# Start of the first input projection: order of activation feeds and matmuls in `pair`

A Trainium2 kernel in Tile, reviewed for correctness before it was run.

## The reference

~~~python
import jax, jax.numpy as jnp
from jax import lax
import numpy as np
D_MODEL = 1024
BATCH = 1
SEQ = 1024
DEPTH = 2
DEC_BATCH = 8
DEC_SEQ = 8
PAST_LEN = 1024
PAGE_SIZE = 128
CONV_DIM = D_MODEL // 2
CONV_WIDTH = 31
SB_HEADS = 8
SB_HEAD_DIM = 64
SB_DIM = SB_HEADS * SB_HEAD_DIM
SB_BIAS_INIT = -6.0
Q_BLOCK = 128
SC_DIM = D_MODEL // 2
SC_WIDTH = 3
POOL_DIM = D_MODEL // 2
POOL_WINDOWS = (2, 4, 8, 16)
POOL_GROUP = POOL_DIM // len(POOL_WINDOWS)
POOL_MAX = max(POOL_WINDOWS)
FFN_DIM = ((-(-8 * D_MODEL // 3) + 255) // 256) * 256
N_EVEN = (DEPTH + 1) // 2
N_ODD = DEPTH // 2
EPS = 1e-6
kernel_name = "hybrid_conformer_stickbreak_shortconv_pool_decode_step"
def rms_norm(x, g):
    xf = x.astype(jnp.float32)
    y = xf * lax.rsqrt(jnp.mean(xf * xf, axis=-1, keepdims=True) + EPS)
    return (y * g.astype(jnp.float32)).astype(x.dtype)
def layer_norm(x, g, b):
    xf = x.astype(jnp.float32)
    mu = jnp.mean(xf, axis=-1, keepdims=True)
    var = jnp.mean(jnp.square(xf - mu), axis=-1, keepdims=True)
    y = (xf - mu) * lax.rsqrt(var + EPS) * g.astype(jnp.float32) + b.astype(jnp.float32)
    return y.astype(x.dtype)
def causal_depthwise_conv(ext, w):
    c = ext.shape[-1]
    return lax.conv_general_dilated(ext, w[:, None, :].astype(ext.dtype), window_strides=(1,), padding='VALID',
                                    dimension_numbers=('NWC', 'WIO', 'NWC'), feature_group_count=c)
def stick_breaking_attention(q, k, v, bias, q_pos, k_pos):
    n, lq, h, dh = q.shape
    qb = min(Q_BLOCK, lq)
    nb = lq // qb
    scale = dh ** -0.5
    qs = q.reshape(n, nb, qb, h, dh).transpose(1, 0, 2, 3, 4)
    ps = q_pos.reshape(nb, qb)
    bias_f = bias.astype(jnp.float32)[None, :, None, None]
    def block(args):
        qblk, pblk = args
        z = jnp.einsum('nqhd,nkhd->nhqk', qblk, k, preferred_element_type=jnp.float32) * scale + bias_f
        mask = k_pos[None, :] < pblk[:, None]
        log_1m = jnp.where(mask, jax.nn.log_sigmoid(-z), 0.0)
        after = lax.cumsum(log_1m, axis=3, reverse=True) - log_1m
        logw = jnp.where(mask, jax.nn.log_sigmoid(z) + after, -jnp.inf)
        wgt = jnp.exp(logw)
        return jnp.einsum('nhqk,nkhd->nqhd', wgt.astype(v.dtype), v)
    out = lax.map(block, (qs, ps))
    return out.transpose(1, 0, 2, 3, 4).reshape(n, lq, h * dh)
def conformer_sb_mixer(hn, conv_prev, k_past, v_past, start, w_in, conv_w, conv_b, ln_g, ln_b, sb_bias, w_out):
    n, L, _ = hn.shape
    proj = hn @ w_in
    a_val, a_gate, q, k, v = jnp.split(
        proj, [CONV_DIM, 2 * CONV_DIM, 2 * CONV_DIM + SB_DIM, 2 * CONV_DIM + 2 * SB_DIM], axis=-1)
    glu = a_val * jax.nn.sigmoid(a_gate)
    ext = jnp.concatenate([conv_prev, glu], axis=1)
    a = causal_depthwise_conv(ext, conv_w) + conv_b
    a = jax.nn.silu(layer_norm(a, ln_g, ln_b))
    new_conv = ext[:, -(CONV_WIDTH - 1):]
    q = q.reshape(n, L, SB_HEADS, SB_HEAD_DIM)
    k = k.reshape(n, L, SB_HEADS, SB_HEAD_DIM)
    v = v.reshape(n, L, SB_HEADS, SB_HEAD_DIM)
    k_all = jnp.concatenate([k_past, k], axis=1)
    v_all = jnp.concatenate([v_past, v], axis=1)
    q_pos = start + jnp.arange(L, dtype=jnp.int32)
    k_pos = jnp.arange(k_all.shape[1], dtype=jnp.int32)
    b = stick_breaking_attention(q, k_all, v_all, sb_bias, q_pos, k_pos)
    out = jnp.concatenate([a, b], axis=-1) @ w_out
    return out, new_conv, k, v
def shortconv_pool_mixer(hn, sc_prev, pool_prev, start, w_in, sc_w, pool_w, pool_scale, w_out):
    n, L, _ = hn.shape
    proj = hn @ w_in
    gb, gc, xv, u = jnp.split(proj, [SC_DIM, 2 * SC_DIM, 3 * SC_DIM], axis=-1)
    ext = jnp.concatenate([sc_prev, gc * xv], axis=1)
    c = gb * causal_depthwise_conv(ext, sc_w)
    new_sc = ext[:, -(SC_WIDTH - 1):]
    p = POOL_MAX - 1
    pext = jnp.concatenate([pool_prev, u], axis=1)
    cs = jnp.pad(jnp.cumsum(pext.astype(jnp.float32), axis=1), ((0, 0), (1, 0), (0, 0)))
    pos = start + jnp.arange(L, dtype=jnp.int32)
    groups = []
    for gi, w in enumerate(POOL_WINDOWS):
        lo, hi = gi * POOL_GROUP, (gi + 1) * POOL_GROUP
        wsum = cs[:, p + 1:p + 1 + L, lo:hi] - cs[:, p + 1 - w:p + 1 - w + L, lo:hi]
        cnt = jnp.minimum(w, pos + 1).astype(jnp.float32)[None, :, None]
        groups.append(wsum / cnt)
    pooled = jnp.concatenate(groups, axis=-1).astype(u.dtype) - u
    pooled = pooled.reshape(n, L, len(POOL_WINDOWS), POOL_GROUP)
    d = jnp.einsum('nlgc,gcd->nlgd', pooled, pool_w).reshape(n, L, POOL_DIM) * pool_scale
    new_pool = pext[:, -p:]
    out = jnp.concatenate([c, d], axis=-1) @ w_out
    return out, new_sc, new_pool
def swiglu(h, w_in, w_out):
    g, u = jnp.split(h @ w_in, 2, axis=-1)
    return (jax.nn.silu(g) * u) @ w_out
def setup_inputs(seed: int = 0) -> dict:
    key = jax.random.key(seed)
    ks = jax.random.split(key, 32)
    n_pages = PAST_LEN // PAGE_SIZE
    n_pool = (5 * DEC_BATCH * n_pages + 3) // 4
    f32 = jnp.float32
    nrm = lambda k, shape, s: (jax.random.normal(k, shape, f32) * s).astype(f32)
    perm = jax.random.permutation(ks[7], n_pool)
    page_table = perm[:DEC_BATCH * n_pages].reshape(DEC_BATCH, n_pages).astype(jnp.int32)
    e_in = 2 * CONV_DIM + 3 * SB_DIM
    o_in = 3 * SC_DIM + POOL_DIM
    return {
        "x_prompt": nrm(ks[0], (BATCH, SEQ, D_MODEL), 1.0),
        "x_sample": nrm(ks[1], (DEC_BATCH, DEC_SEQ, D_MODEL), 1.0),
        "cache_k": nrm(ks[2], (N_EVEN, n_pool, PAGE_SIZE, SB_HEADS, SB_HEAD_DIM), 1.0),
        "cache_v": nrm(ks[3], (N_EVEN, n_pool, PAGE_SIZE, SB_HEADS, SB_HEAD_DIM), 1.0),
        "state_conformer": nrm(ks[4], (N_EVEN, DEC_BATCH, CONV_WIDTH - 1, CONV_DIM), 0.5),
        "state_shortconv": nrm(ks[5], (N_ODD, DEC_BATCH, SC_WIDTH - 1, SC_DIM), 1.0),
        "state_pool": nrm(ks[6], (N_ODD, DEC_BATCH, POOL_MAX - 1, POOL_DIM), 1.0),
        "page_table": page_table,
        "norm_mix_g": 1.0 + nrm(ks[8], (DEPTH, D_MODEL), 0.02),
        "norm_ffn_g": 1.0 + nrm(ks[9], (DEPTH, D_MODEL), 0.02),
        "norm_final_g": 1.0 + nrm(ks[10], (D_MODEL,), 0.02),
        "w_in_even": nrm(ks[11], (N_EVEN, D_MODEL, e_in), D_MODEL ** -0.5),
        "conv_a_w": nrm(ks[12], (N_EVEN, CONV_WIDTH, CONV_DIM), CONV_WIDTH ** -0.5),
        "conv_a_b": nrm(ks[13], (N_EVEN, CONV_DIM), 0.01),
        "ln_a_g": 1.0 + nrm(ks[14], (N_EVEN, CONV_DIM), 0.02),
        "ln_a_b": nrm(ks[15], (N_EVEN, CONV_DIM), 0.01),
        "sb_bias": SB_BIAS_INIT + nrm(ks[24], (N_EVEN, SB_HEADS), 0.5),
        "w_out_even": nrm(ks[16], (N_EVEN, CONV_DIM + SB_DIM, D_MODEL), (CONV_DIM + SB_DIM) ** -0.5),
        "w_in_odd": nrm(ks[17], (N_ODD, D_MODEL, o_in), D_MODEL ** -0.5),
        "conv_c_w": nrm(ks[18], (N_ODD, SC_WIDTH, SC_DIM), SC_WIDTH ** -0.5),
        "pool_w": nrm(ks[19], (N_ODD, len(POOL_WINDOWS), POOL_GROUP, POOL_GROUP), POOL_GROUP ** -0.5),
        "pool_scale": 1.0 + nrm(ks[20], (N_ODD, POOL_DIM), 0.1),
        "w_out_odd": nrm(ks[21], (N_ODD, SC_DIM + POOL_DIM, D_MODEL), (SC_DIM + POOL_DIM) ** -0.5),
        "w_ffn_in": nrm(ks[22], (DEPTH, D_MODEL, 2 * FFN_DIM), D_MODEL ** -0.5),
        "w_ffn_out": nrm(ks[23], (DEPTH, FFN_DIM, D_MODEL), FFN_DIM ** -0.5),
    }
def reference(x_prompt, x_sample, cache_k, cache_v, state_conformer, state_shortconv, state_pool, page_table,
              norm_mix_g, norm_ffn_g, norm_final_g, w_in_even, conv_a_w, conv_a_b, ln_a_g, ln_a_b, sb_bias,
              w_out_even, w_in_odd, conv_c_w, pool_w, pool_scale, w_out_odd, w_ffn_in, w_ffn_out):
    def trunk(x, start, conv_prev, k_past, v_past, sc_prev, pool_prev):
        h = x
        new_conv, new_k, new_v, new_sc, new_pool = [], [], [], [], []
        for layer in range(DEPTH):
            i = layer // 2
            hn = rms_norm(h, norm_mix_g[layer])
            if layer % 2 == 0:
                mix, c_new, k_new, v_new = conformer_sb_mixer(
                    hn, conv_prev(i), k_past(i), v_past(i), start, w_in_even[i], conv_a_w[i], conv_a_b[i],
                    ln_a_g[i], ln_a_b[i], sb_bias[i], w_out_even[i])
                new_conv.append(c_new)
                new_k.append(k_new)
                new_v.append(v_new)
            else:
                mix, s_new, p_new = shortconv_pool_mixer(
                    hn, sc_prev(i), pool_prev(i), start, w_in_odd[i], conv_c_w[i], pool_w[i], pool_scale[i],
                    w_out_odd[i])
                new_sc.append(s_new)
                new_pool.append(p_new)
            h = h + mix
            h = h + swiglu(rms_norm(h, norm_ffn_g[layer]), w_ffn_in[layer], w_ffn_out[layer])
        y = rms_norm(h, norm_final_g)
        return (y, jnp.stack(new_k), jnp.stack(new_v), jnp.stack(new_conv), jnp.stack(new_sc), jnp.stack(new_pool))
    bp, dt = x_prompt.shape[0], x_prompt.dtype
    y_p, k_p, v_p, conv_p, sc_p, pool_p = trunk(
        x_prompt, 0,
        lambda i: jnp.zeros((bp, CONV_WIDTH - 1, CONV_DIM), dt),
        lambda i: jnp.zeros((bp, 0, SB_HEADS, SB_HEAD_DIM), dt),
        lambda i: jnp.zeros((bp, 0, SB_HEADS, SB_HEAD_DIM), dt),
        lambda i: jnp.zeros((bp, SC_WIDTH - 1, SC_DIM), dt),
        lambda i: jnp.zeros((bp, POOL_MAX - 1, POOL_DIM), dt))
    bs = x_sample.shape[0]
    past_len = page_table.shape[1] * cache_k.shape[2]
    gather = lambda cache, i: cache[i][page_table].reshape(bs, past_len, SB_HEADS, SB_HEAD_DIM)
    y_s, k_s, v_s, conv_s, sc_s, pool_s = trunk(
        x_sample, past_len,
        lambda i: state_conformer[i],
        lambda i: gather(cache_k, i),
        lambda i: gather(cache_v, i),
        lambda i: state_shortconv[i],
        lambda i: state_pool[i])
    return (y_p, y_s, k_p, v_p, k_s, v_s, conv_p, conv_s, sc_p, sc_s, pool_p, pool_s)
_drawn_inputs = setup_inputs
def setup_inputs(seed=0):
    import zlib
    import numpy as np
    out = dict(_drawn_inputs(seed))
    spreads = {}
    factors = {'norm_ffn_g': 2.757,
     'norm_final_g': 24.936,
     'conv_a_b': 4.755,
     'ln_a_g': 3.784,
     'ln_a_b': 8.0,
     'sb_bias': 29.592,
     'pool_scale': 4.523,
     'cache_k': 8.0,
     'cache_v': 8.0}
    for name, (base, spread) in spreads.items():
        noise = np.random.default_rng([zlib.crc32(name.encode()), seed]).standard_normal(out[name].shape)
        drawn = base * np.exp(spread * noise) if base else spread * noise
        out[name] = __import__('jax').numpy.asarray(drawn.astype(out[name].dtype))
    for name, factor in factors.items():
        out[name] = (out[name] * factor).astype(out[name].dtype)
    return out
~~~

## The kernel before

This version passed the check below.

Parts that the change does not touch are left out, as marked.

~~~python
from contextlib import ExitStack
import concourse.bass as bass
import concourse.tile as tile
from concourse import mybir
from concourse._compat import with_exitstack
from concourse.masks import make_identity
F = mybir.dt.float32
FR = mybir.dt.float32r
I32 = mybir.dt.int32
AF = mybir.ActivationFunctionType
OP = mybir.AluOpType
PSUM = bass.MemoryType.PSUM
DRAM = bass.MemoryType.DRAM
D = 1024
SEQ = 1024
NS = 64
T = SEQ + NS
KC = D // 128
FFN = 2816
NF = FFN // 128
CW = 31
EPS = 1e-6
EXT = CW - 1 + SEQ
SCW = 8 + CW - 1
# ... lines 25 to 32 left out
HALF = 512
GA = Grp(0, HALF, (0, 1, 512, 0))
GB = Grp(HALF, T, (0, 2, 288, 0))
GT = Grp(0, T, (0, 1, 512, 0), (1, 2, 288, 512))
# ... lines 37 to 40 left out
def trunk_kernel(ctx, tc, x_prompt, x_sample, cache_k, cache_v, state_conformer, state_shortconv, state_pool,
# ... lines 42 to 46 left out
    consts = ctx.enter_context(tc.tile_pool(name="consts", bufs=1))
    wpool = ctx.enter_context(tc.tile_pool(name="wpool", bufs=3))
    hpool = ctx.enter_context(tc.tile_pool(name="hpool", bufs=1))
    dram = ctx.enter_context(tc.tile_pool(name="dram", bufs=1, space=DRAM))
    ctx.enter_context(tc.manual_schedule())
    x1stack = ExitStack()
    x1p = x1stack.enter_context(tc.tile_pool(name="x1b", bufs=1, side="right"))
    x1 = [x1p.tile([128, 2, GB.n], FR, name=f"x1_{c}") for c in range(KC)]
    gstack = ExitStack()
    tmpbox = [gstack.enter_context(tc.tile_pool(name="tmpg", bufs=4, side="right")), 640]
    def tmp():
        return tmpbox[0].tile([128, tmpbox[1]], F, name="tmp")
    ident = consts.tile([128, 128], F, name="ident")
    make_identity(nc, ident)
    ones = consts.tile([128, 128], F, name="ones")
    dve.memset(ones, 1.0)
    eps = consts.tile([128, 1], F, name="eps")
    dve.memset(eps, EPS)
    par = consts.tile([128, 208], F, name="par")
    CONVW, MIXG, FFNG, FING, CONVB, LNG, LNB, SCWT, PSC = 0, 124, 140, 156, 164, 168, 172, 176, 188
    ss = consts.tile([128, 1152], F, name="ss")
    pool.memset(ss, 0.0)
    rr = consts.tile([128, T], F, name="rr")
    rstd = consts.tile([128, 9], F, name="rstd")
    nw = consts.tile([128, 2, 9], F, name="nw")
    hb = hpool.tile([128, KC, T], F, name="hb")
    park = dram.tile([128, KC, T], F, name="park")
# ... lines 74 to 103 left out
    EVEN = [(j, c) for c in range(4) for j in (0, 1, 2, 3)] + [(4, c) for c in range(4)]
# ... lines 105 to 111 left out
    ODD = [(j, c) for c in range(4) for j in (3, 1, 2, 0)]
# ... lines 113 to 121 left out
    def w_load(upto):
        while nxt[0] < min(upto, len(loads)) and nxt[0] - 4 not in stage:
            i = nxt[0]
            src, kt = loads[i]
            stage[i] = wpool.tile([128, 1024], F, name="stage", bufs=4)
# ... lines 127 to 132 left out
    def w_split(upto):
        while nxt[1] < min(upto, len(seq)):
# ... lines 135 to 137 left out
            hl = wpool.tile([128, 2, 1024], FR, name="hl", bufs=3)
# ... lines 139 to 145 left out
            else:
                sg, su = stage.get(a), stage.get(b)
                if r == 0:
                    sums["a"], sums["b"] = (sums["p"].tile([128, n], F, name=f"sum{n}") for n in (1024, 512))
# ... lines 150 to 158 left out
                                     cut(src=(sa[:, lo], sa[:, hi])))]
                    if thin[0]:
                        parts_.extend(todo)
                    else:
                        for f in todo:
                            f()
                else:
                    while parts_:
                        parts_.pop(0)()
                    if r == 2:
                        sums["c"] = sums["p"].tile([128, 512], F, name="sum_c")
                        dve.tensor_tensor(sums["c"], sg[:, hi], sa[:, lo], op=OP.subtract)
                    cut(src=(sb, sg[:, lo]) if r == 1 else (su[:, hi], sg[:, hi]) if r == 2 else (sums["c"],))
                if r == 2:
                    stage.pop(a), stage.pop(b)
                hls[i] = hl.rearrange("p s (f k n) -> p s f k n", f=2, k=4)
            nxt[1] += 1
    wj = [0]
    def w_next(live=0):
        j = wj[0]
        wj[0] += 1
        w_split(j + 3 - live)
        w_load(need(j + 6 - live))
        return hls.pop(j)
    def mm3(g, acc, wh, wl, x, first, last):
        for s, (w, xi) in enumerate(((wh, 0), (wh, 1), (wl, 0))):
            for b, (c0, c1) in enumerate(g.blocks):
                xs, o = (x, 0) if not isinstance(x, tuple) else (x[0], 0) if c0 < x[2] else (x[1], x[2])
                pe.matmul(acc[:, b, :c1 - c0], w, xs[:, xi, c0 - o:c1 - o],
                          start=first and s == 0, stop=last and s == 2)
    def split(dst, src, g=None):
        if g is None:
            act.activation(dst[:, 0], src, AF.Copy)
            dve.tensor_tensor(dst[:, 1], src, f32(dst[:, 0]), op=OP.subtract)
        else:
            act.activation(dst[:, 0], src, AF.Copy, scale=g)
            dve.scalar_tensor_tensor(dst[:, 1], src, g, f32(dst[:, 0]), op0=OP.mult, op1=OP.subtract)
    def add_squares(g, src, first):
        if first:
            act.activation(ss[:, g.cs], src, AF.Square)
            return
        t = tmp()
        act.activation(t[:, :g.n], src, AF.Square)
        pool.tensor_tensor(ss[:, g.cs], ss[:, g.cs], t[:, :g.n], op=OP.add)
    def norm_cols(ps, count, t0, t1):
        m = ps()
        c = slice(t0, t1)
        for t in range(t0, t1):
            pe.matmul(m[:, t:t + 1], ss[:, t * 128:t * 128 + 128], ones[:, 0:1], start=True, stop=True)
        r = rstd[:, c]
        act.activation(r, m[:, c], AF.Sqrt, bias=eps, scale=1.0 / count)
        dve.tensor_scalar(nw[:, 0, c], m[:, c], 1.0 / count, EPS, op0=OP.mult, op1=OP.add)
        dve.reciprocal(r, r)
        dve.tensor_tensor(nw[:, 1, c], r, r, op=OP.mult)
        dve.tensor_tensor(nw[:, 1, c], nw[:, 1, c], nw[:, 0, c], op=OP.mult)
        dve.tensor_scalar(nw[:, 1, c], nw[:, 1, c], -0.5, 1.5, op0=OP.mult, op1=OP.add)
        dve.tensor_tensor(r, r, nw[:, 1, c], op=OP.mult)
    def norm_a(g, ps, count, dg=None):
        norm_cols(ps, count, g.t0, g.t1)
        k = g.t1 - g.t0
        dg = tmp() if dg is None else dg
        dve.tensor_tensor(dg[:, :k * 128].rearrange("p (t n) -> p t n", t=k),
                          ident[:, None, :].to_broadcast([128, k, 128]),
                          rstd[:, g.t0:g.t1, None].to_broadcast([128, k, 128]), op=OP.mult)
        return dg
    def spread(g, ps, src, scale):
        for c0 in range(0, g.n, 512):
            c1 = min(c0 + 512, g.n)
            m = ps()
            pe.matmul(m[:, :c1 - c0], ones, src[:, c0:c1], start=True, stop=True)
            act.activation(rr[:, g.c0 + c0:g.c0 + c1], m[:, :c1 - c0], AF.Copy, scale=scale)
    def norm_b(g, ps, dg):
        spread(g, ps, dg, 1.0)
    def scaled(g, dst, acc):
        for a, d, r in parts(g, acc, dst, rr[:, g.cs]):
            dve.tensor_tensor(d, a, r, op=OP.mult)
    def added(g, dst, acc):
        for a, d in parts(g, acc, dst):
            dve.tensor_tensor(d, a, d, op=OP.add)
    post = []
    late = []
    def flush():
        todo = post + late
        post.clear()
        late.clear()
        for f in todo:
            f()
    K0 = list(range(KC))
    def block(g, a, h, x, ks=K0, mid=None, slot=None):
        for i, k in enumerate(ks):
            if i == 4 and mid:
                mid()
            if slot and i in (2, 4, 6):
                slot()
            mm3(g, a, h[:, 0, k], h[:, 1, k], x[k], k == ks[0], k == ks[-1])
    def pair(g, accs, x, ks, hooks, slot=None, skew=0, early=None):
        st = ((accs(), w_next()), (accs(), w_next(1)))
        for i in range(KC + skew):
            for (a, h), j in zip(st, (i, i - skew)):
                if 0 <= j < KC:
                    k = ks[j]
                    mm3(g, a, h[:, 0, k], h[:, 1, k], x[k], j == 0, j == KC - 1)
            if early and i == KC - 1:
                early(st[0][0])
            if i < skew:
                continue
            for f in hooks.get(k, []):
                f()
            if slot and j < KC - 1:
                slot()
        return st[0][0], st[1][0]
    flow = []
    def bg():
        while flow:
            try:
                next(flow[0])
                return
            except StopIteration:
                flow.pop(0)
    def drain():
        while flow:
            for piece in flow[0]:
                assert piece is not None
            flow.pop(0)
    def run_in(g, accs, x, evacs, hooks, ks=K0, tail=(lambda: None,) * 2):
        a0, a1 = pair(g, accs, x, K0, hooks)
        evacs[0](a0)
        evacs[1](a1)
        for i, e in enumerate(evacs[2:]):
            h = w_next()
            a = accs()
            end = i == len(evacs) - 3
            block(g, a, h, x, ks if end else K0, flush)
            if end:
                tail[0]()
            e(a)
            if end:
                tail[1]()
        flush()
    lowq = []
    def low(n=0):
        while len(lowq) > n:
            lowq.pop(0)()
    def prep(g, x, n, gain, squares=False):
        o, i = x[n][:, :, :g.n], hb[:, n, g.cs]
        act.activation(o[:, 0], i, AF.Copy, scale=gain)
        if squares:
            add_squares(g, i, n == 0)
        lowq.append(lambda: dve.scalar_tensor_tensor(o[:, 1], i, gain, f32(o[:, 0]), op0=OP.mult, op1=OP.subtract))
    def mix_operand(g, x, ks):
        for c in ks:
            split(x[c][:, :, :g.n], hb[:, c, g.cs])
            sp.dma_start(hb[:, c, g.cs], park[:, c, g.cs])
    def run_out(g, accs, x, gcol, ks=K0, slot=lambda: None, then=None):
        then = then or (g, x)
        def fin(n, a):
            added(g, hb[:, n, g.cs], a)
            add_squares(g, hb[:, n, g.cs], n == 0)
        a0, a1 = pair(g, accs, x, ks, {ks[0]: [flush]}, slot)
        fin(0, a0)
        fin(1, a1)
        for n in range(2, 6):
            slot()
            h = w_next()
            a = accs()
            block(g, a, h, x, ks, slot=slot)
            fin(n, a)
        slot()
        a0, a1 = pair(g, accs, x, K0, {k: [lambda k=k: prep(*then, k, pc(gcol + k)), lambda: low(0)]
                                       for k in range(6)}, slot, skew=2, early=lambda a: fin(6, a))
        w_split(wj[0] + 3)
        for n, a in ((6, a0), (7, a1)):
            if n == 7:
                fin(n, a)
            prep(*then, n, pc(gcol + n))
            low(1)
        low()
    def norm_hooks(g, ps, count=D, at=(4, 6)):
        box = {}
        def fa():
            box["d"] = norm_a(g, ps, count)
        return {at[0]: [fa], at[1]: [lambda: norm_b(g, ps, box["d"])]}
    def out_block(g, a, h, i, hh, first=True, last=True):
        for k in range(2):
            mm3(g, a, h[:, 0, k, i * 128:i * 128 + 128], h[:, 1, k, i * 128:i * 128 + 128], hh[:, k],
                first and k == 0, last and k == 1)
    def out_both(g, accs, hh, fin, slot, ready=lambda: None):
        a, h = {}, {}
        for n0 in (0, 4):
            for n, part in ((0, 0), (1, 0), (2, 0), (0, 1), (1, 1), (3, 0), (2, 1), (3, 1)):
                if (n, part) == (0, part):
                    h[part] = w_next(part)
                    if part and n0 == 0:
                        ready()
                if part == 0:
                    a[n] = accs()
                out_block(g, a[n], h[part], n, hh[part], part == 0, part == 1)
                if part:
                    fin(n0 + n, a[n])
                if (n0, part) == (0, 0) and n < 2:
                    flush()
                    if n == 0:
                        continue
                slot()
    def run_ffn(g, accs, ps, hidp, x, last, sig=False, slot=lambda: None, forms=None, plain=NF,
                free=lambda: None, hw=None, both=True):
        G = NF // 2
# ... lines 366 to 384 left out
        def to_hid(f):
            if f // 2 not in hid:
                hid[f // 2] = hidp.tile([128, 2, 2, hw or n], FR, name="hid")[:, :, :, :n]
# ... lines 388 to 411 left out
        def strassen(f):
# ... lines 413 to 430 left out
            G_, U, P = tmp(), tmp(), tmp()
# ... lines 432 to 484 left out
    pt = consts.tile([1, 64], I32, name="pt")
# ... lines 486 to 488 left out
    brow = consts.tile([128, 2], F, name="brow")
    bh = consts.tile([128, 2, 8], F, name="bh")
    late8 = consts.tile([128, 8], F, name="late8")
    early = consts.tile([128, 8], F, name="early")
    sel = consts.tile([128, 64], F, name="sel")
    halo = consts.tile([128, 4, CW - 1], F, name="halo")
    ip = consts.tile([128, 8], I32, name="ip")
    ij = consts.tile([128, 8], I32, name="ij")
    def attention_constants():
        sp.dma_start(pt, page_table.rearrange("b (o n) -> o (b n)", o=1))
        for i in range(2):
            sp.dma_start(brow[64 * i:64 * i + 64, 0:1],
                         bass.AP(tensor=sb_bias.tensor, offset=sb_bias.offset, ap=[[1, 8], [0, 8], [1, 1]]))
        sp.dma_start(bh[:, 0], bass.AP(tensor=sb_bias.tensor, offset=sb_bias.offset, ap=[[0, 128], [1, 8]]))
        dve.tensor_scalar(brow[:, 1:2], brow[:, 0:1], -1.0, None, op0=OP.mult)
        dve.tensor_scalar(bh[:, 1], bh[:, 0], -1.0, None, op0=OP.mult)
        pool.iota(ip, pattern=[[0, 8]], base=0, channel_multiplier=1)
        pool.iota(ij, pattern=[[1, 8]], base=0, channel_multiplier=0)
        dve.tensor_scalar(ip, ip, 7, None, op0=OP.bitwise_and)
        dve.tensor_tensor(late8, ij, ip, op=OP.is_ge)
        dve.tensor_tensor(early, ij, ip, op=OP.is_lt)
        dve.tensor_copy(sel[0:64], ident[0:64, 0:64])
        dve.tensor_copy(sel[64:128], ident[64:128, 64:128])
    astack = ExitStack()
    x1ap = astack.enter_context(tc.tile_pool(name="x1a", bufs=1, side="right"))
    x1a = [x1ap.tile([128, 2, GA.n], FR, name=f"x1a_{c}") for c in range(KC)]
    pstack = ExitStack()
    mp = pstack.enter_context(tc.tile_pool(name="mp", bufs=2, space=PSUM))
    accstack = ExitStack()
    accbox = {}
    def acc_pool(g, bufs):
        accstack.close()
        accbox["p"] = accstack.enter_context(tc.tile_pool(name=f"acc{g.c0}_{g.n}", bufs=bufs, space=PSUM))
        accbox["g"] = g
    def accs():
        return accbox["p"].tile([128, len(accbox["g"].blocks), 512], F, name="acc")
    def ms():
        return mp.tile([128, 512], F, name="m")
    acc_pool(GA, 3)
    kstack = ExitStack()
    kp_ = kstack.enter_context(tc.tile_pool(name="kpool", bufs=1))
    kall = kp_.tile([128, 4, T], F, name="kall")
    qall = hb[:, 4:8]
    aall = hb[:, 0:4]
    ststack = ExitStack()
    st = ststack.enter_context(tc.tile_pool(name="start", bufs=1, side="right"))
    pr1 = st.tile([128, 128], F, name="pr1")
    pr2 = st.tile([128, 128], F, name="pr2")
    xt = {}
    def load_x(hf, t, c0=0, c1=512):
        c = slice(hf * 512 + c0, hf * 512 + c1)
        if c0 == 0:
            xt[hf, t] = st.tile([128, D // 2], F, name="xt", bufs=10)
        if t < 8:
            sp.dma_start(xt[hf, t][:, c0:c1], x_prompt[0, t * 128:t * 128 + 128, c])
        else:
            sp.dma_start(xt[hf, t][:64], x_sample.rearrange("b q c -> (b q) c")[:, c])
    act.activation(eps, eps, AF.Copy)
    act.dma_start(pr2[0:16], norm_mix_g.rearrange("l (c p) -> (l c) p", p=128))
    for t in range(4):
        load_x(0, t, 0, 128)
    w_load(2)
    for t in range(4):
        load_x(0, t, 128, 512)
    for t in range(4):
        load_x(1, t)
    w_load(3)
    for src, c0, n in ((norm_ffn_g.rearrange("l (c p) -> (l c) p", p=128), FFNG, 16),
                       (norm_final_g.rearrange("(c p) -> c p", p=128), FING, 8),
                       (conv_a_b.rearrange("l (c p) -> (l c) p", p=128), CONVB, 4),
                       (ln_a_g.rearrange("l (c p) -> (l c) p", p=128), LNG, 4),
                       (ln_a_b.rearrange("l (c p) -> (l c) p", p=128), LNB, 4),
                       (conv_c_w[0].rearrange("j (c p) -> (j c) p", p=128), SCWT, 12),
                       (pool_scale.rearrange("l (c p) -> (l c) p", p=128), PSC, 4)):
        sp.dma_start(pr2[c0 - 124:c0 - 124 + n], src)
    sp.dma_start(pr1[:124], conv_a_w[0].rearrange("j (c p) -> (j c) p", p=128))
    m = ms()
    pe.transpose(m[:, 0:16], pr2[:16], ident[:16, :16])
    dve.tensor_copy(par[:, MIXG:MIXG + 16], m[:, 0:16])
    def rest():
        m = ms()
        pe.transpose(m[:, 0:124], pr1[:124], ident[:124, :124])
        pe.transpose(m[:, 124:192], pr2[:68], ident[:68, :68])
        dve.tensor_copy(par[:, 0:MIXG], m[:, 0:MIXG])
        dve.tensor_copy(par[:, FFNG:192], m[:, FFNG:192])
    def feed(g, x, c):
        hf, cc = divmod(c, 4)
        for t0 in range(g.t0, g.t1, 4):
            m = ms()
            for t in range(t0, min(t0 + 4, g.t1)):
                n = 128 if t < 8 else 64
                pe.transpose(m[:, (t - t0) * 128:(t - t0) * 128 + n], xt[hf, t][:n, cc * 128:cc * 128 + 128],
                             ident[:n, :n])
            n = 512 if t0 < 8 else 64
            if t0 == 4:
                act.activation(hb[:, c, t0 * 128:t0 * 128 + n], m[:, :n], AF.Copy)
            else:
                dve.tensor_copy(hb[:, c, t0 * 128:t0 * 128 + n], m[:, :n])
        sp.dma_start(park[:, c, g.cs], hb[:, c, g.cs])
        prep(g, x, c, pc(MIXG + c), squares=True)
        low(0 if c == KC - 1 else 1)
    feed(GA, x1a, 0)
    w_split(2)
    feed(GA, x1a, 1)
    feed(GA, x1a, 2)
    hooks = {c - 3: [lambda c=c: feed(GA, x1a, c)] for c in range(3, KC)}
    hooks[5] = [rest]
    a0, a1 = pair(GA, accs, x1a, K0, hooks)
    raw = [tmp(), tmp()]
    for a, o in parts(GA, a0, raw[0]):
        act.activation(o, a, AF.Copy)
    for a, o in parts(GA, a1, raw[1]):
        dve.tensor_copy(o, a)
    for hf in range(2):
        for t in range(4, 9):
            load_x(hf, t)
    attention_constants()
    def tok(ap):
        return ap.rearrange("p (b q) -> p b q", b=8)
    glu_done = set()
    held = {}
    rowp = {}
    def rescaled(g, t, a):
        if a is None:
            dve.tensor_tensor(t[:, :g.n], t[:, :g.n], rr[:, g.cs], op=OP.mult)
        else:
            scaled(g, t[:, :g.n], a)
    def ev_av(g, c):
        def f(a, t=None):
            held["v"] = tmp() if t is None else t
            rescaled(g, held["v"], a)
        return f
    def ev_ag(g, c):
        def f(a, s=None):
            t, s = held.pop("v"), tmp() if s is None else s
            rescaled(g, s, a)
            act.activation(s[:, :g.n], s[:, :g.n], AF.Sigmoid)
            o = aall[:, c]
            pool.tensor_tensor(o[:, g.cs], t[:, :g.n], s[:, :g.n], op=OP.mult)
            def g2():
                if g is GA:
                    act.activation(halo[:, c], o[:, HALF - (CW - 1):HALF], AF.Copy)
                else:
                    crow = rowp["crow"]
                    m = ms()
                    n0 = SEQ - (CW - 1)
                    pe.transpose(m[:T - n0, 0:128], o[:, n0:T], ident)
                    act.activation(crow[:T - n0, c * 128:c * 128 + 128], m[:T - n0, 0:128], AF.Copy)
                    if c == 3:
                        sp.dma_start(conv_p[0, 0], crow[0:CW - 1])
                        for b in range(8):
                            sp.dma_start(conv_s[0, b, CW - 1 - 8:], crow[CW - 1 + 8 * b:CW - 1 + 8 * b + 8])
                glu_done.add((g.c0, c))
            post.append(g2)
        return f
    def rows_out(g, src, dst_p, dst_s, hp):
        kt = tmp().rearrange("p (t c) -> p t c", t=5)
        m = ms()
        for t in range(4):
            pe.transpose(m[:, t * 128:t * 128 + 128], src[:, t * 128:t * 128 + 128], ident)
        act.activation(kt[:, 0:4], m.rearrange("p (t c) -> p t c", t=4), AF.Copy)
        if g is GB:
            m = ms()
            pe.transpose(m[:64, 0:128], src[:, 512:576], ident)
            act.activation(kt[:64, 4], m[:64, 0:128], AF.Copy)
        c = slice(hp * 128, hp * 128 + 128)
        sp.dma_start(dst_p.rearrange("a b (t p) h d -> p (a b t) (h d)", p=128)[:, g.t0:g.t0 + 4, c], kt[:, 0:4])
        if g is GB:
            sp.dma_start(dst_s.rearrange("a b q h d -> (a b q) (h d)")[:, c], kt[:64, 4])
    def ev_q(g, hp):
        return lambda a: scaled(g, qall[:, hp, g.cs], a)
    def ev_k(g, hp):
        def f(a):
            scaled(g, kall[:, hp, g.cs], a)
            post.append(lambda: rows_out(g, kall[:, hp, g.cs], k_p, k_s, hp))
        return f
    def ev_v(g, hp):
        def f(a):
            t = tmp()
            scaled(g, t[:, :g.n], a)
            post.append(lambda: rows_out(g, t, v_p, v_s, hp))
        return f
    OFF = 5
    def conv_a(ep, cp):
        g, last = GA, []
        for c in range(4):
            while (g.c0, c) not in glu_done:
                yield None
            a = aall[:, c, g.cs]
            ext = ep.tile([128, CW - 1 + HALF], F, name="ext")
            a2 = ep.tile([128, HALF], F, name="a2", bufs=2)
            acc = cp.tile([128, 512], F, name="cacc", bufs=2)
            pool.memset(ext[:, 0:CW - 1], 0.0)
            act.activation(ext[:, CW - 1:], a, AF.Copy)
            def otap(j):
                t = a2 if j == 0 else ep.tile([128, HALF], F, name="tapb", bufs=2)
                act.activation(t, ext[:, j:j + HALF], AF.Copy, scale=pc(CONVW + j * 4 + c))
                if j:
                    pool.tensor_tensor(a2, a2, t, op=OP.add)
            yield 1
            for j in range(OFF, CW):
                w, i = pc(CONVW + j * 4 + c), ext[:, j:j + HALF]
                if j == OFF:
                    dve.tensor_scalar(acc, i, w, pc(CONVB + c), op0=OP.mult, op1=OP.add)
                else:
                    dve.scalar_tensor_tensor(acc, i, w, acc, op0=OP.mult, op1=OP.add)
                if j == OFF + 7 and last:
                    last.pop()()
                if j % 4 == 1 and j // 4 <= OFF:
# ... lines 698 to 704 left out
    def conv_b(ep, cp):
        stc = {}
        def load_state(c):
            stc[c] = ep.tile([128, 2, 128], F, name="stc", bufs=2)
# ... lines 709 to 712 left out
        for c in range(4):
            assert (GB.c0, c) in glu_done
            a, s = aall[:, c, HALF:SEQ], tok(aall[:, c, SEQ:T])
            ext = ep.tile([128, CW - 1 + HALF + 8 * SCW], F, name="ext")
            es = ext[:, CW - 1 + HALF:].rearrange("p (b r) -> p b r", b=8)
            acc = cp.tile([128, 512], F, name="cacc")
# ... lines 719 to 734 left out
            LATE = 6
            todo = list(range(0, 8, 2))
            new = ep.tile([128, 8, 8], F, name="snew")
# ... lines 738 to 791 left out
    def attention(g):
        i0, i1 = g.t0, g.t0 + 4
        NKEY = 128 * i1
        units = [(h, i) for h in range(8) for i in range(i1 - 1, i0 - 1, -1)]
        with ExitStack() as es_:
            pa = es_.enter_context(tc.tile_pool(name=f"pa{g.c0}", bufs=1))
            zp = es_.enter_context(tc.tile_pool(name=f"zp{g.c0}", bufs=1, space=PSUM, side="right"))
            op_ = es_.enter_context(tc.tile_pool(name=f"op{g.c0}", bufs=1, space=PSUM, side="right"))
            qz = [pa.tile([128, HALF], FR, name=f"qz{i}") for i in range(2)]
# ... lines 801 to 803 left out
            def operands(h):
                hp, hh = divmod(h, 2)
                r, o = slice(hh * 64, hh * 64 + 64), slice(64 - hh * 64, 128 - hh * 64)
                k = kt_[h] = pa.tile([128, NKEY], FR, name="kt", bufs=2)
                q = qa[h] = pa.tile([128, HALF], FR, name="qa", bufs=2)
# ... lines 809 to 816 left out
            def load_v(h):
                vrow[h] = pa.tile([128, i1, 64], F, name="vrow", bufs=2)
                sp.dma_start(vrow[h], v_p[0, 0].rearrange("(t p) h d -> p t h d", p=128)[:, 0:i1, h])
            bt, qt, wt = {}, {}, {}
            def s1(u):
# ... lines 822 to 826 left out
                z = zp.tile([128, 1 if g is GA else 2, 512], F, name="z2")
# ... lines 828 to 831 left out
                q = qt[u] = pa.tile([128, NKEY], F, name="q2", bufs=2)
                be = bt[u] = pa.tile([128, NKEY], F, name="be", bufs=2)
# ... lines 834 to 847 left out
            def s3(u):
                i = units[u][1]
                be = bt.pop(u)
                w = wt[u] = pa.tile([128, i1, 128], F, name="wt")
# ... lines 852 to 857 left out
            def s4(u):
# ... lines 859 to 861 left out
                o = op_.tile([64, 128], F, name="o2")
# ... lines 863 to 891 left out
    def sample():
        units = [(bp, kb, b2) for bp in range(4) for kb in range(3) for b2 in range(2)]
        kpages = [(2 * bp + b2) * 8 + 3 * kb + i for bp, kb, b2 in units for i in range((3, 3, 2)[kb])]
        NK = 1032
        NB = (384, 384, 264)
        with ExitStack() as es_:
            sa = es_.enter_context(tc.tile_pool(name="sa", bufs=1))
            zp = es_.enter_context(tc.tile_pool(name="zps", bufs=1, space=PSUM, side="right"))
            op_ = es_.enter_context(tc.tile_pool(name="ops", bufs=1, space=PSUM, side="right"))
            kst = {}
            KP = 6
            def load_k(upto):
                while len(kst) < min(upto, 64):
                    j = kpages[len(kst)]
                    kst[j] = sa.tile([128, 512], F, name="kst", bufs=KP)
                    page_to(kst[j], cache_k, j)
            qb = sa.tile([128, 2, 576], FR, name="qb")
            pool.memset(f32(qb), 0.0)
            vnew = sa.tile([128, 512], F, name="vnew")
# ... lines 911 to 921 left out
            def load_v(upto):
                while nv[0] < min(upto, 32):
                    i = nv[0]
                    nv[0] += 1
                    vst[i] = sa.tile([128, 2, 512], F, name="vst", bufs=2)
# ... lines 927 to 929 left out
            def trans(u, pr, i):
# ... lines 931 to 933 left out
                if i == 0:
                    load_k(kpages.index(j) + n)
                    kth[u, pr] = sa.tile([128, 2, 2, 384], FR, name="kth", bufs=2)
# ... lines 937 to 952 left out
            def score(u, pr):
                bp, kb, b2 = units[u]
                if pr == 0:
                    z[u] = zp.tile([128, 512], F, name="z")
# ... lines 957 to 963 left out
            def score_b(u):
# ... lines 965 to 967 left out
                if b2 == 0:
                    zs[bp] = sa.tile([128, 384], F, name="zs")
# ... lines 970 to 972 left out
                if b2 == 1:
                    if kb == 0:
                        bet[bp] = sa.tile([128, NK], F, name="bet")
                        qf[bp] = sa.tile([128, NK], F, name="qf")
# ... lines 977 to 990 left out
            def weights_b(bp):
                b, q = bet[bp], qf.pop(bp)
                dve.tensor_tensor(b[:, 0:NK - 1], b[:, 0:NK - 1], q[:, 1:NK], op=OP.mult)
                wx[bp] = sa.tile([128, 128], F, name="wx")
# ... lines 995 to 998 left out
            def weights_t(bp):
                def part(c0, n):
                    if c0 == 0:
                        wts[bp] = sa.tile([128, 9, 128], F, name="wts")
# ... lines 1003 to 1015 left out
            def pv(i):
                bp, b2, k = vpages[i]
                if k == 0:
                    osum[bp] = op_.tile([64, 512], F, name="o")
# ... lines 1020 to 1053 left out
            while s < len(steps) or chain or pvq or fins:
# ... lines 1055 to 1087 left out
                yield 2
    def in_proj(g, x, first, slot):
        evs = [(ev_av, ev_ag, ev_q, ev_k, ev_v)[j](g, c) for j, c in EVEN]
        for i in range(first, len(evs)):
            h = w_next()
            a = accs()
            if i == first and first:
                box = {}
                block(g, a, h, x, mid=lambda: box.setdefault("d", norm_a(g, ms, D)))
                held_back = a
                continue
            elif i == first + 1 and first:
                block(g, a, h, x)
                norm_b(g, ms, box["d"])
                evs[first](held_back)
                evs[i](a)
                for j in range(2):
# ... lines 1105 to 1114 left out
    def flow_ab():
        while "start" not in phase:
            yield None
        with tc.tile_pool(name="conv", bufs=1) as ep, \
                tc.tile_pool(name="cacc", bufs=1, space=PSUM, side="right") as cp:
# ... lines 1120 to 1126 left out
    def slot_a():
        t, turn[0] = turn[0] - 6, turn[0] + 1
        if 0 <= t < 2 * KC and t % 2 == 0:
            feed(GB, x1, t // 2)
        if t == 2 * KC + 3:
            phase["d"] = norm_a(GB, ms, D)
# ... lines 1133 to 1136 left out
        bg()
    in_proj(GA, x1a, 2, slot_a)
    astack.close()
    acc_pool(GB, 2)
# ... lines 1141 to 1143 left out
    rowp["crow"] = rstack.enter_context(tc.tile_pool(name="crowp", bufs=1, side="right")).tile(
# ... lines 1145 to 1150 left out
    hidp = hstack.enter_context(tc.tile_pool(name="hid0", bufs=2, side="right"))
    knew = hstack.enter_context(tc.tile_pool(name="knewp", bufs=1, side="right")).tile([128, 4, NS], F, name="knew")
    act.activation(knew, kall[:, :, SEQ:T], AF.Copy)
    def flow_c():
        yield from attention(GB)
        kstack.close()
        with tc.tile_pool(name="convb", bufs=1) as ep, \
                tc.tile_pool(name="caccb", bufs=1, space=PSUM, side="right") as cp:
# ... lines 1159 to 1195 left out
    def to_mixer(hh):
        assert not sq and not jobs
        def ready():
            nonlocal x1
            gstack.close()
            r1p = r1stack.enter_context(tc.tile_pool(name="r1", bufs=1, side="right"))
            x1 = [(x1[c], r1p.tile([128, 2, GB.n], FR, name=f"x1t_{c}"), HALF) for c in range(KC)]
            tmpbox[:] = [tstack.enter_context(tc.tile_pool(name="tmps", bufs=3, side="right")), 1152]
# ... lines 1204 to 1212 left out
    def make_forms(g, fp, gcol):
# ... lines 1214 to 1216 left out
        xs = [fp.tile([128, 3 * w2], F, name=f"xs{k}") for k in range(4)]
        tt = [[fp.tile([128, 2, g.n], FR, name=f"tt{k}_{i}") for i in range(2)] for k in range(4)]
# ... lines 1219 to 1253 left out
    with tc.tile_pool(name="hid0b", bufs=2) as hidp:
        fstack = ExitStack()
        fp = sums["p"] = fstack.enter_context(tc.tile_pool(name="forms", bufs=1))
# ... lines 1257 to 1279 left out
    UX = 15 + SEQ
    with tc.tile_pool(name="mx", bufs=1) as mx:
        st2 = mx.tile([128, 2, 512], F, name="st2")
# ... lines 1283 to 1285 left out
        pws = mx.tile([128, 4, 128], F, name="pws")
        sp.dma_start(pws, pool_w[0].rearrange("g c d -> c g d"))
        pwp = mx.tile([128, 2, 4, 128], FR, name="pwp")
# ... lines 1289 to 1291 left out
        rowc = mx.tile([128, 512], F, name="rowc")
        rowu = mx.tile([128, 512], F, name="rowu")
# ... lines 1294 to 1305 left out
        def ev_xv(c):
            def f(a):
# ... lines 1308 to 1310 left out
                def f2():
                    pool.tensor_tensor(g[:, :T], g[:, :T], t[:, :T], op=OP.mult)
                    ext = mx.tile([128, 2 + SEQ + 80], F, name="ext1")
# ... lines 1314 to 1337 left out
        def ev_u(c):
            def f(a):
                t = tmp()
                scaled(GT, t[:, :T], a)
                def f2():
                    ux = mx.tile([128, UX + 8 * 23], F, name="ux")
# ... lines 1344 to 1357 left out
                    e = mx.tile([128, UX + 8 * 23], F, name="e")
# ... lines 1359 to 1378 left out
                    pp = mx.tile([128, 2, T], FR, name="pp")
# ... lines 1380 to 1391 left out
        KS = [4, 5, 6, 7, 0, 1, 2, 3]
        xa, xb = [x[0] for x in x1], [x[1] for x in x1]
        hooks = norm_hooks(GT, ms)
        hooks[6].append(lambda: split(pwp, pws))
        run_in(GT, accs, x1, evs, hooks, ks=KS,
               tail=(lambda: mix_operand(GA, xa, KS[:1]), lambda: mix_operand(GA, xa, KS[1:7])))
        mix_operand(GA, xa, KS[-1:])
    x1h = ExitStack()
    xp = x1h.enter_context(tc.tile_pool(name="x1h", bufs=1))
    W2 = GB.n // 2
    b2 = [xp.tile([128, 2, GB.n], FR, name=f"b2_{k}") for k in range(4)]
    b1 = [xp.tile([128, 2, W2], FR, name=f"b1_{k}") for k in range(4)]
    tstack.close()
    tmpbox[:] = [tstack.enter_context(tc.tile_pool(name="tmpo", bufs=2, side="right")), 576]
    acc_pool(GB, 3)
    fstack = ExitStack()
    sums["p"] = fstack.enter_context(tc.tile_pool(name="sums1", bufs=1))
# ... lines 1409 to 1423 left out
    def forms_a(ep):
        for _ in range(3):
            yield 1
        dg = norm_a(GA, ms, D, ep.tile([128, 1024], F, name="fa"))
# ... lines 1428 to 1432 left out
        for k in range(4):
            fa, fb = (ep.tile([128, 1024], F, name=n) for n in ("fa", "fb"))
# ... lines 1435 to 1465 left out
    with tc.tile_pool(name="fab", bufs=1) as ep:
# ... lines 1467 to 1478 left out
    fp = fstack.enter_context(tc.tile_pool(name="forms1", bufs=1))
    tmpbox[:] = [ystack0.enter_context(tc.tile_pool(name="tmph", bufs=4, side="right")), 640]
    hidp1 = ystack0.enter_context(tc.tile_pool(name="hid1", bufs=2, side="right"))
    xs = [fp.tile([128, 2 * GB.n], F, name=f"xs{k}") for k in range(4)]
    L, R = slice(0, W2), slice(W2, GB.n)
# ... lines 1484 to 1497 left out
    def free_a():
# ... lines 1499 to 1505 left out
        def last_part(k):
            if k == 0:
                rest_b["t"] = hidp1.tile([128, 2, 2, GB.n], FR, name="hid").rearrange(
                    "p a s (b n) -> p (a s) b n", b=2)
            piece(rest_b["t"][:, k], parts_b(k)[3])
        def job(k):
# ... lines 1512 to 1514 left out
            t3 = b12 if k > 1 else fp.tile([128, W2], F, name="t3", bufs=2)
# ... lines 1516 to 1561 left out
    def rows_a():
        gh = []
        for i in range(2):
            gh.append(fp.tile([128, 2 * GB.n], F, name=f"xs{2 + i}")[:, 0:512])
# ... lines 1566 to 1573 left out
        for t in range(4):
            for i in range(2):
# ... lines 1576 to 1578 left out
                y = fp.tile([128, 2 * GB.n], F, name=f"xs{i}")[:, 0:512]
# ... lines 1580 to 1584 left out
    YB = ((0, 256), (256, 576))
    def to_y(hh):
        accstack.close()
        yp = ystack.enter_context(tc.tile_pool(name="yp", bufs=1))
        blkp = ystack.enter_context(tc.tile_pool(name="blkp", bufs=6, space=PSUM))
        y = yp.tile([128, 5, D], F, name="y")
        gall = yp.tile([128, D], F, name="gall")
        sp.dma_start(gall, bass.AP(tensor=norm_final_g.tensor, offset=norm_final_g.offset, ap=[[0, 128], [1, D]]))
        h0, h1 = w_next(), w_next(1)
        def item(q):
            blk, n = divmod(q, 8)
            c0, c1 = YB[blk]
            a = blkp.tile([128, 512], F, name="blk")[:, :c1 - c0]
# ... lines 1598 to 1639 left out
        LAG = 2
# ... lines 1641 to 1656 left out
_INS = ['x_prompt', 'x_sample', 'cache_k', 'cache_v', 'state_conformer', 'state_shortconv', 'state_pool', 'page_table',
        'norm_mix_g', 'norm_ffn_g', 'norm_final_g', 'w_in_even', 'conv_a_w', 'conv_a_b', 'ln_a_g', 'ln_a_b', 'sb_bias',
        'w_out_even', 'w_in_odd', 'conv_c_w', 'pool_w', 'pool_scale', 'w_out_odd', 'w_ffn_in', 'w_ffn_out']
_OUTS = [((1, 1024, 1024), 'float32'), ((8, 8, 1024), 'float32'),
# ... lines 1661 to 1665 left out
def kernel(**inputs):
# ... lines 1667 to 1673 left out
    for name in _INS:
        a = _np.ascontiguousarray(inputs[name])
        arrays[f"in_{name}_dram"] = a
        args.append(nc.dram_tensor(f"in_{name}_dram", a.shape, _mybir.dt.from_np(a.dtype), kind="ExternalInput").ap())
    for i, (shape, dtype) in enumerate(_OUTS):
        dt = _mybir.dt.from_np(_np.dtype(dtype))
        args.append(nc.dram_tensor(f"out_{i}_dram", shape, dt, kind="ExternalOutput").ap())
# ... lines 1681 to 1685 left out
~~~

## The change

The kernel's opening is bound by the wait before the first projection matmul. Only feature chunk 0 is now transposed and prepared ahead of `pair`. Chunk 1 is fed from a new one-shot "first" hook after the first stream's first `mm3`, and chunk 2 joins chunk 3 in the hook of step 0. TensorE can then begin the projection two feeds earlier, while VectorE and ScalarE prepare the following chunks beneath it.

~~~diff
--- before.py
+++ after.py
@@ -257,8 +257,10 @@
             for (a, h), j in zip(st, (i, i - skew)):
                 if 0 <= j < KC:
                     k = ks[j]
                     mm3(g, a, h[:, 0, k], h[:, 1, k], x[k], j == 0, j == KC - 1)
+                for f in hooks.pop("first", []):
+                    f()
             if early and i == KC - 1:
                 early(st[0][0])
             if i < skew:
                 continue
@@ -588,11 +590,11 @@
         prep(g, x, c, pc(MIXG + c), squares=True)
         low(0 if c == KC - 1 else 1)
     feed(GA, x1a, 0)
     w_split(2)
-    feed(GA, x1a, 1)
-    feed(GA, x1a, 2)
     hooks = {c - 3: [lambda c=c: feed(GA, x1a, c)] for c in range(3, KC)}
+    hooks[0].insert(0, lambda: feed(GA, x1a, 2))
+    hooks["first"] = [lambda: feed(GA, x1a, 1)]
     hooks[5] = [rest]
     a0, a1 = pair(GA, accs, x1a, K0, hooks)
     raw = [tmp(), tmp()]
     for a, o in parts(GA, a0, raw[0]):
~~~

## The check

The check is the build for the chip, then a run in the instruction-level simulator with its race detector on. The run must end, and the outputs must be finite and agree with the reference within bounds. The ways it can end:

A. it passes
B. a data race: two accesses to the same memory (SBUF, PSUM or DRAM) that nothing orders, a PSUM bank conflict among them
C. a semaphore race: a wait that different increments can meet, or an increment or clear that is not ordered with a wait and can change what the wait sees
D. deadlock or hang: instructions wait on each other for ever, whether the build finds the cycle, the simulator stops, or the run times out
E. NaN or inf turns up in an output or on the way
F. wrong values: finite, but they differ from the reference by more than the check allows
G. a read of memory that was never written or still holds another tile's data, or an access out of bounds
H. the build refuses the kernel: no space, an operand or instruction that the hardware rules do not allow, or a check of the builder such as low-precision accumulation
I. the chip stops the program with an error

## The review, before the run

**Hook mechanics.** `hooks.pop("first", [])` sits in the inner loop, so it fires once, after stream 0's `mm3` at i=0 and before stream 1's. Other callers pass dicts without that key and get the empty default. The later lookup uses integer keys, so nothing collides. Safe.

**High halves.** `prep` writes `o[:, 0]` at once. Chunk 1 is fed before i=1 and chunk 2 in `hooks[0]` before i=2. Chunks 3 to 7 keep their places. Every high half precedes its matmul in program order.

**Low halves: the place that deserves the least trust.** `prep` does not write `o[:, 1]`. It appends a lambda to `lowq`, and `feed` ends with `low(0 if c == KC - 1 else 1)`, which runs entries only while `len(lowq) > 1`.

Trace before the change:
- `feed(0)` leaves low 0 queued.
- `feed(1)` emits low 0.
- `feed(2)` emits low 1 and leaves low 2 queued.
- `pair` starts with chunks 0 and 1 complete. `feed(3)` in `hooks[0]` emits low 2 before i=2.

Trace after the change:
- `feed(GA, x1a, 0)` leaves the queue at length 1, and `low(1)` pops nothing.
- `w_split(2)`, `accs()` and `w_next()` follow. Their visible code touches weights and never `lowq`.
- The first `mm3` runs with k=0. Its second pass is `(wh, 1)`, which reads `x1a[0][:, 1, 0:512]`.
- Only afterwards does the "first" hook call `feed(1)`, whose `low(1)` emits the write of `x1a[0][:, 1]`.

The first stream's `wh·x_lo` matmul therefore precedes the only write of that half. Tile derives dependencies from the order in which accesses are recorded. It makes the later VectorE write wait for the matmul (write after read), not the reverse. The tile already has its slot, because `o[:, 0]` was written.

Those bytes are fresh. `x1ap` lies on the right-hand stack beyond `x1b` and `tmpg`, and no pool has been closed by then, so no older tile's data is there. The simulator has NaN in the 128×512 low half. `acc` of stream 0 becomes NaN, then `raw[0]`, then the GLU value of conv chunk 0.

Stream 1's `mm3` for k=0 comes after the hook, so it sees low 0. Later chunks are fine: `feed(2)` emits low 1 and `feed(3)` emits low 2, both in `hooks[0]`. Only the very first `mm3` is wrong.

**Races.** The late write of `x1a[0][:, 1]` is ordered behind the matmul read. `ss` is initialised by `feed(0)` (`n == 0`) and accumulated in the same chunk order as before.

**PSUM.** `ms()` rotates 2 one-bank slots and the GA accumulators use 3 banks. Transposes interleaved with an open accumulation group go to `m`'s own banks, so `start=True` in `acc` is not disturbed. This pattern already existed with the hooks for chunks 3 to 7.

**Deadlock.** PE order is now `mm3`(0), transposes for chunk 1, `mm3`(0) of stream 1. VectorE's low 0 waits on PE work that waits on nothing later. `stage` (4 slots) and `hl` (3 slots) are requested by the same `w_split`/`w_load` calls. The park DMAs for chunks 1 and 2 move behind some weight loads on the SP queue, and nothing in those loads needs them. No cycle.

**Space, shapes, dtypes.** There are no new tiles and no new instruction forms. The `tmp()` requests in `add_squares` are the same in number and order, within 4 slots.

**Numerics.** The arithmetic is otherwise identical. If the unwritten half happened to be zero, the error would be only the lost low term, but the simulator fills it with NaN.

The remaining doubt is how the failure is reported: as a read of unwritten memory, or as a NaN reaching the matmul result.

A 4%, B 2%, C 0%, D 1%, E 34%, F 2%, G 56%, H 1%, I 0%

Forecast: G.

## The result

The version read memory that it had not written, or went out of bounds.

~~~text
RuntimeError: Attempt to read data for sbuf tensor x1a_0_111 (id: 32) accessed memory that's uninitialized
~~~

## The repair

A later version passed the same check. Against the failing version:

~~~diff
--- before.py
+++ after.py
@@ -584,18 +584,19 @@
             n = 512 if t0 < 8 else 64
             if t0 == 4:
                 act.activation(hb[:, c, t0 * 128:t0 * 128 + n], m[:, :n], AF.Copy)
             else:
                 dve.tensor_copy(hb[:, c, t0 * 128:t0 * 128 + n], m[:, :n])
         sp.dma_start(park[:, c, g.cs], hb[:, c, g.cs])
         prep(g, x, c, pc(MIXG + c), squares=True)
         low(0 if c == KC - 1 else 1)
     feed(GA, x1a, 0)
+    low()
     w_split(2)
     hooks = {c - 3: [lambda c=c: feed(GA, x1a, c)] for c in range(3, KC)}
     hooks[0].insert(0, lambda: feed(GA, x1a, 2))
     hooks["first"] = [lambda: feed(GA, x1a, 1)]
     hooks[5] = [rest]
     a0, a1 = pair(GA, accs, x1a, K0, hooks)
     raw = [tmp(), tmp()]
     for a, o in parts(GA, a0, raw[0]):
         act.activation(o, a, AF.Copy)
~~~

## Why

The run stopped on a read of `x1a_0`, the operand tile of feature chunk 0, at bytes that nothing had written. The tile has two halves. `prep` writes the high half immediately with `act.activation(o[:, 0], i, AF.Copy, scale=gain)`. The low half is only queued, by `lowq.append(lambda: dve.scalar_tensor_tensor(o[:, 1], ...))`. The instruction does not exist until `low` pops that lambda.

`feed` ends with `low(0 if c == KC - 1 else 1)`, and `low(n)` pops while `len(lowq) > n`. For every chunk but the last, one entry therefore stays behind. The low half of such a chunk is emitted by the next feed that runs.

Before the change, the queue ran like this:
- `feed(GA, x1a, 0)` left [0].
- `feed(GA, x1a, 1)` made [0, 1] and popped 0.
- `feed(GA, x1a, 2)` made [1, 2] and popped 1.
- `pair` then started with chunks 0 and 1 complete.

After the change, only `feed(GA, x1a, 0)` runs before `pair`, so the queue is [0] and no low half has been emitted. At i = 0, stream 0 calls `mm3` with k = 0. Its three passes are `((wh, 0), (wh, 1), (wl, 0))`. The second reads `x[0][:, 1]`, the low half. The hook that would emit the write, `for f in hooks.pop("first", [])`, runs only after that `mm3` has been issued.

Dependency tracking cannot repair this. It follows the order in which accesses are recorded, so the later write is made to wait for the read, not the other way round.

No other reader fits the message. Stream 1's `mm3` for k = 0 comes after the hook, whose `feed(GA, x1a, 1)` pops 0. The queued VectorE instruction itself reads `o[:, 0]`, which is written.

The repair is the single added line `low()` after `feed(GA, x1a, 0)`. With the default n = 0 it empties the queue, so the write of `x1a[0][:, 1]` is recorded before `pair`. This cures the order and does not merely silence the check, because the matmul now depends on the real value.

The rest still works with the queue empty at that point. The "first" hook leaves [1]. In `hooks[0]`, `feed(GA, x1a, 2)` pops 1 and `feed(GA, x1a, 3)` pops 2, both before i = 1. From there each feed stays ahead of its matmul, and chunk 7 drains the queue. The hook lines in `pair` and the reordering of feeds are unchanged in the repaired version, which passed; they are sound once chunk 0 is complete.

The message names the tensor but neither the instruction nor the half. Those are deduced from the code and from the repair working. Whether the new order saves time is not shown.

## On a chip

Yes, by the code: TensorE would read the low half before VectorE writes it, so stream 0's first accumulation would take in the high weights times whatever those SBUF bytes held, in place of the chunk 0 low correction. Nothing shown says what the bytes would hold or how large the error would be, and no chip run is shown.

## The review in hindsight

The forecast was right in letter and in cause. The step that decided it was tracing the length of `lowq` instead of only the order of the feeds: "`feed(GA, x1a, 0)` leaves the queue at length 1, and `low(1)` pops nothing." Setting that beside the `(wh, 1)` pass of the first `mm3` put the read ahead of its only write.

The high halves alone would have looked safe, since every `o[:, 0]` still precedes its matmul.

The review also asked whether the bytes could belong to an older tile and closed that, which fits the tool's word "uninitialized". It left 34% on a NaN being reported first. The run stopped at the read itself, so the NaN path it described through `acc` and `raw[0]` was never reached.

## What to carry to other kernels

When a helper defers part of its work to a queue that a later call drains, moving that later call also moves the deferred write, and removing it delays or drops the write. Trace the queue's length call by call up to the first consumer, and check each half of a split operand separately. Automatic dependency tracking orders accesses as they are recorded, so it does not rescue a read that the code issues before the write.
